# A change to a kernel

A Trainium2 kernel in Tile. Each change is traced through the code before it is run; then its result is given, and at the end why.

## The inputs

From the reference program:

~~~python
D_MODEL = 1024
BATCH = 1
SEQ = 512
DEPTH = 1
DEC_BATCH = 8
DEC_SEQ = 4
PAST_LEN = 2048
PAGE_SIZE = 128
MIX_W = D_MODEL
ATT_W = MIX_W // 2
HG_W = MIX_W - ATT_W
ATT_DH = 64
ATT_H = ATT_W // ATT_DH
DIL_PATTERNS = ((128, 1), (512, 4), (2048, 16))
MAX_WINDOW = 2048
Q_BLOCK = 128
HG_DK = 128
HG_H = HG_W // HG_DK
HG_DV = HG_W // HG_H
HG_CHUNK = 64
N_MEM = 256
X_H = 4
X_DH = 128
X_W = X_H * X_DH
D_FF = 2816
CONV_W = 3
EPS = 1e-6
IN_COLS = 3 * ATT_W + 4 * HG_W
IN_SPLITS = (ATT_W, 2 * ATT_W, 3 * ATT_W, 3 * ATT_W + HG_W, 3 * ATT_W + 2 * HG_W, 3 * ATT_W + 3 * HG_W)
kernel_name = 'hymba_hgrn2_dilated_decoder_step'
_drawn_inputs = setup_inputs
def setup_inputs(seed: int = 0) -> dict:
    key = jax.random.key(seed)
    ks = iter(jax.random.split(key, 40))
    nrm = lambda shape, scale=1.0: jax.random.normal(next(ks), shape, jnp.float32) * scale
    gain = lambda shape: 1.0 + 0.02 * jax.random.normal(next(ks), shape, jnp.float32)
    win_buf = min(MAX_WINDOW, PAST_LEN)
    return {
        'x_prompt': nrm((BATCH, SEQ, D_MODEL)),
        'x_sample': nrm((DEC_BATCH, DEC_SEQ, D_MODEL)),
        'cache_win_k': nrm((DEPTH, DEC_BATCH, win_buf, ATT_H, ATT_DH)),
        'cache_win_v': nrm((DEPTH, DEC_BATCH, win_buf, ATT_H, ATT_DH)),
        'state_hgrn': nrm((DEPTH, DEC_BATCH, HG_H, HG_DK, HG_DV), 0.1),
        'state_ffn_conv': nrm((DEPTH, DEC_BATCH, CONV_W - 1, D_FF)),
        'cache_mem_k': nrm((DEPTH, DEC_BATCH, N_MEM, X_H, X_DH)),
        'cache_mem_v': nrm((DEPTH, DEC_BATCH, N_MEM, X_H, X_DH)),
        'mem_prompt': nrm((BATCH, N_MEM, D_MODEL)),
        'hg_lb_logits': nrm((DEPTH + 1, HG_W)),
        'norm_mix': gain((DEPTH, D_MODEL)),
        'w_in': nrm((DEPTH, D_MODEL, IN_COLS), D_MODEL ** -0.5),
        'att_out_norm': gain((DEPTH, ATT_W)),
        'hg_out_norm': gain((DEPTH, HG_W)),
        'w_out': nrm((DEPTH, MIX_W, D_MODEL), MIX_W ** -0.5),
        'norm_cross': gain((DEPTH, D_MODEL)),
        'norm_mem': gain((DEPTH, D_MODEL)),
        'w_cq': nrm((DEPTH, D_MODEL, X_W), D_MODEL ** -0.5),
        'w_ck': nrm((DEPTH, D_MODEL, X_W), D_MODEL ** -0.5),
        'w_cv': nrm((DEPTH, D_MODEL, X_W), D_MODEL ** -0.5),
        'w_co': nrm((DEPTH, X_W, D_MODEL), X_W ** -0.5),
        'norm_ffn': gain((DEPTH, D_MODEL)),
        'w_gate': nrm((DEPTH, D_MODEL, D_FF), D_MODEL ** -0.5),
        'w_up': nrm((DEPTH, D_MODEL, D_FF), D_MODEL ** -0.5),
        'conv_w': nrm((DEPTH, CONV_W, D_FF), CONV_W ** -0.5),
        'conv_b': nrm((DEPTH, D_FF), 0.01),
        'w_down': nrm((DEPTH, D_FF, D_MODEL), D_FF ** -0.5),
        'norm_final': gain((D_MODEL,)),
    }
def setup_inputs(seed=0):
    import zlib
    import numpy as np
    out = dict(_drawn_inputs(seed))
    spreads = {}
    factors = {'att_out_norm': 4.812,
     'hg_out_norm': 8.0,
     'norm_cross': 8.0,
     'norm_mem': 2.866,
     'norm_ffn': 7.433,
     'conv_b': 34.638,
     'norm_final': 30.057}
    for name, (base, spread) in spreads.items():
        noise = np.random.default_rng([zlib.crc32(name.encode()), seed]).standard_normal(out[name].shape)
        drawn = base * np.exp(spread * noise) if base else spread * noise
        out[name] = __import__('jax').numpy.asarray(drawn.astype(out[name].dtype))
    for name, factor in factors.items():
        out[name] = (out[name] * factor).astype(out[name].dtype)
    return out
~~~

## The kernel

This version passes the check below. Parts that the changes do not touch are left out, as marked.

~~~python
import math
from contextlib import ExitStack
import numpy as np
import concourse.bass as bass
import concourse.tile as tile
from concourse import mybir
from concourse._compat import with_exitstack
F32 = mybir.dt.float32
F32R = mybir.dt.float32r
AF = mybir.ActivationFunctionType
ALU = mybir.AluOpType
AX = mybir.AxisListType
D = 1024
SEQ = 512
NB = 8
TS = 4
NS = NB * TS
N = SEQ + NS
KT = D // 128
PAST = 2048
NMEM = 256
DFF = 2816
FT = DFF // 128
EPS = 1e-6
NH = 8
XH = 4
# ... lines 27 to 31 left out
LEVELS = (1, 2, 4, 8, 16, 32, 64)
FW = 564
NA = 59
ROWS = [16 * i + j for i in range(96) for j in range(TS)] + list(range(1536, 2048))
NR = len(ROWS)
# ... lines 37 to 43 stand in the diff
NCK = NR // 128
VEC_COLS = {}
CST_COLS = {}
def _span(table, name, n):
    at = sum(b - a for a, b in table.values())
    table[name] = (at, at + n)
for _n, _c in (("norm_mix", KT), ("norm_cross", KT), ("norm_mem", KT), ("norm_ffn", KT), ("norm_final", KT),
               ("att_out_norm", 4), ("hg_out_norm", 4), ("lb0", 4), ("lb1", 4), ("conv_w0", FT), ("conv_w1", FT),
               ("conv_w2", FT), ("conv_b", FT)):
# ... lines 53 to 59 stand in the diff
def _counts(d):
    d = np.asarray(d)
    return (((d >= 0) & (d <= 128)).astype(np.int64) + ((d >= 0) & (d <= 512) & (d % 4 == 0))
# ... lines 63 to 66 left out
def _constants():
    c = np.zeros((128, NCST), np.float32)
    def put(name, a):
        lo, hi = CST_COLS[name]
        c[:a.shape[0], lo:hi] = a.reshape(a.shape[0], hi - lo)
# ... lines 72 to 81 left out
    rows = np.array(ROWS)
# ... lines 83 to 99 left out
    put("mask_b", np.stack([level(w) for w in (0, 1, 2)], 1).astype(np.float32))
    put("mask_s", np.stack([level(w) for w in (0, 1, 2)], 1).astype(np.float32))
    put("batch", ((p[:32, None] // TS) == np.arange(NB)[None, :]).astype(np.float32))
    put("h8", (h[:, None] == np.arange(8)[None, :]).astype(np.float32))
# ... lines 104 to 109 stand in the diff
    def __init__(self):
        self.live = []
    def add(self, gen):
        self.live.append(gen)
        return gen
    def pump(self):
        for g in list(self.live):
            if next(g, self) is self:
                self.live.remove(g)
    def drain(self, *gens):
        while any(g in self.live for g in gens):
            self.pump()
@with_exitstack
def tile_decoder_step(ctx: ExitStack, tc: tile.TileContext, xT, memT, kwT, vw, s0, conv_in, mkT, mv, vecs, cst,
# ... lines 124 to 126 left out
    one = ctx.enter_context(tc.tile_pool(name="one", bufs=1))
    act = ctx.enter_context(tc.tile_pool(name="act", bufs=1))
    wgt = ctx.enter_context(tc.tile_pool(name="wgt", bufs=1))
    strm_ctx = ExitStack()
# ... lines 131 to 138 stand in the diff
        return one.tile([128, n], F32, tag=f"small{n}", name=name, bufs=16)
    def PD(name):
        return psum.tile([128, 512], F32, tag="dense", name=name, bufs=2)
    def PX(name):
        return psum.tile([128, 512], F32, tag="aux", name=name, bufs=5)
    def PDEC(name):
        return psum.tile([128, 512], F32, tag="dec", name=name, bufs=1)
    sides = Sides()
    evacs, pending = [], []
    def flush():
        while evacs:
            evacs.pop(0)()
        while pending:
            pending.pop(0)()
    def step():
        flush()
        sides.pump()
# ... lines 156 to 160 left out
    def V(name, i=0):
        return vec[:, VEC_COLS[name][0] + i:VEC_COLS[name][0] + i + 1]
    def C(name):
        return cs[:, CST_COLS[name][0]:CST_COLS[name][1]]
    specs = [w_in[p] for p in range(4)]
    for what, i in MIX_ORDER:
# ... lines 167 to 173 stand in the diff
                specs += [w_up[j], w_gate[j]]
        else:
            specs += [w_down[m][:, 128 * k0:128 * k1] for m in range(KT)]
    class Weights:
        def __init__(self):
            self.raw, self.hl, self.i = {}, {}, 0
        def load(self, i):
            if i < len(specs) and i not in self.raw:
                src = specs[i]
                if len(src.shape) == 2:
                    src = src.rearrange("p (k c) -> p k c", c=128)
# ... lines 185 to 187 left out
                if src.shape[2] != 128:
                    dst = dst.rearrange("p k c -> p (k c)").rearrange("p (k c) -> p k c", c=src.shape[2])
                nc.sync.dma_start(dst, src)
                self.raw[i] = (t, k)
# ... lines 192 to 202 stand in the diff
            return self.hl[self.i]
        def advance(self):
            self.load(self.i + 1)
            self.load(self.i + 2)
            self.load(self.i + 3)
            self.split(self.i + 1)
            self.i += 1
    ws = Weights()
# ... lines 211 to 231 left out
    class Stream:
        def __init__(self):
            self.tiles, self.i, self.n = [], 0, 0
        def load(self):
            if self.n < len(streams):
                src, w = streams[self.n]
                t = strm.tile([128, 4, 256], F32, tag="st", name=f"st{self.n}", bufs=AHEAD)
# ... lines 239 to 241 left out
        def take(self):
            t = self.tiles[self.i]
            self.i += 1
# ... lines 245 to 275 stand in the diff
        nc.vector.scalar_tensor_tensor(lo, src, g, hi.bitcast(F32), op0=ALU.mult, op1=ALU.subtract)
        return hi, lo
    def split_into(hl, src, g, c0, c1):
        hi, lo = (t[:, c0:c1] for t in hl)
        nc.scalar.activation(hi, src, AF.Copy, scale=g)
        nc.vector.scalar_tensor_tensor(lo, src, g, hi.bitcast(F32), op0=ALU.mult, op1=ALU.subtract)
    def split_plain(src, name):
        hi, lo = R(f"{name}h"), R(f"{name}l")
# ... lines 284 to 293 stand in the diff
            nc.scalar.activation(r[:, n0:n0 + m], ps[:, :m], AF.Ln, bias=eps, scale=1.0 / width)
            nc.scalar.activation(r[:, n0:n0 + m], r[:, n0:n0 + m], AF.Exp, scale=-0.5)
    def at_once(gen):
        for _ in gen:
            pass
# ... lines 299 to 314 stand in the diff
    for i in range(KT):
        nc.sync.dma_start(xin[i][:, :N], xT[128 * i:128 * i + 128, :])
        if i == 3:
            ws.load(1)
    mid = CST_COLS["dist"][0]
    nc.sync.dma_start(cs[:, :mid], cst[:, :mid])
    ws.load(2)
    nc.sync.dma_start(cs[:, mid:], cst[:, mid:])
    for _ in range(AHEAD):
# ... lines 324 to 335 stand in the diff
            if scale is None:
                nc.vector.tensor_tensor(out[:, n0:n0 + n], ps[:, :n], r_mix[:, n0:n0 + n], op=ALU.mult)
            else:
                nc.vector.scalar_tensor_tensor(out[:, n0:n0 + n], ps[:, :n], scale, r_mix[:, n0:n0 + n],
                                               op0=ALU.mult, op1=ALU.mult)
        dense(xs, name, evac, after=(lambda: after(out)) if after else None)
        return out
    def by_token(src, name):
        ps = PX(f"pst_{name}")
        for c in range(4):
            nc.tensor.transpose(ps[:, 128 * c:128 * c + 128], src[:, 128 * c:128 * c + 128], C("ident"))
        return ps
    def by_token_s(src, name):
        ps = PX(f"pss_{name}")
        nc.tensor.matmul(ps[:NS, :128], src[:, SEQ:N], C("ident"), start=True, stop=True)
# ... lines 351 to 355 left out
    dbias = C("dbias")
    def fill_qbd(p, q):
        for hh in range(2):
            rows = slice(64 * hh, 64 * hh + 64)
# ... lines 360 to 368 stand in the diff
            s = strm.tile([128, NR + NS], F32, tag="ds", name=f"ds{g}", bufs=2)
            mx = small(f"dmx{g}", 2)
            for hf in range(2):
                ps = PDEC(f"psd{g}{hf}")
                n = HALF + (NS if hf else 0)
                for p in range(4):
                    for qu in range(2):
                        kt = stream.take()
                        for b in range(4):
                            nc.tensor.matmul(ps[32 * b:32 * b + 32, QUART * qu:QUART * qu + QUART],
                                             qbd[:, 4 * g + b, p, :], kt[:, b, :QUART], start=p == 0 and qu == 0,
                                             stop=p == 3, skip_group_check=True)
                        stream.load()
                        if hf and qu:
# ... lines 383 to 390 stand in the diff
                                               op1=ALU.max, accum_out=mx[:, hf:hf + 1])
                if hf:
                    m2 = small(f"dm2{g}")
                    nc.vector.tensor_tensor_reduce(s[:, NR:], ps[:, HALF:n], dbias[:, NR + NS * g:NR + NS * g + NS],
                                                   1.0, NEG, op0=ALU.add, op1=ALU.max, accum_out=m2)
            m1, den = small(f"dm1{g}"), small(f"dden{g}")
# ... lines 397 to 403 left out
        for g in range(2):
# ... lines 405 to 412 left out
                        nc.tensor.transpose(ps[:, 128 * c:128 * c + 128], s[:, 128 * ck:128 * ck + 128], C("ident"))
                    else:
                        nc.tensor.transpose(ps[:NS, 128 * c:128 * c + 128], s[:, NR:NR + NS], C("ident"))
# ... lines 416 to 423 left out
            po = PDEC(f"psdo{g}")
            for ck in range(NCK):
                for fh in range(2):
                    vs = stream.take()
                    for b in range(4):
                        at = 128 * (ck % 4) + 32 * b
                        nc.tensor.matmul(po[32 * b:32 * b + 32, 256 * fh:256 * fh + 256],
# ... lines 431 to 441 stand in the diff
    def own_blocks(out, ps):
        nc.vector.tensor_tensor(out[:, :512].rearrange("p (h d) -> p h d", h=8),
                                ps.rearrange("p (h d) -> p h d", h=8),
                                C("h8")[:, :, None].to_broadcast([128, 8, 64]), op=ALU.mult)
    def decode_finish(out):
        oms = []
        for g in range(2):
            po = PX(f"psdn{g}")
            for b in range(4):
                nc.tensor.matmul(po[32 * b:32 * b + 32, :], pnew[g][:, 32 * b:32 * b + 32], vnew, start=True, stop=True)
            om = A(f"domn{g}")
            own_blocks(om, po)
            oms.append(om)
        yield
        px = PX("psds")
        for g in range(2):
            for p in range(4):
                at = slice(32 * p + 16 * g, 32 * p + 16 * g + 16)
                for i, om in enumerate((om_old[g], oms[g])):
                    nc.tensor.matmul(px[:, at], om[:, 128 * p:128 * p + 128], C("sel8"), start=i == 0, stop=i == 1)
        yield
        nc.scalar.copy(attS, px[:, :128].rearrange("p (q n) -> p q n", q=4))
        flat = attS.rearrange("p q n -> p (q n)")
# ... lines 465 to 471 stand in the diff
    def prompt_attention(p, q, k, v):
        pst = by_token(v, f"v{p}")
# ... lines 474 to 479 left out
        for hh in range(2):
            nc.vector.scalar_tensor_tensor(bias[hh][:, :512], C("dist"), -(2.0 ** -(2 * p + hh + 1)), C("lnc"),
                                           op0=ALU.mult, op1=ALU.add)
        po = PX(f"psO{p}")
        S, P, T, PT = {}, {}, {}, {}
# ... lines 485 to 491 left out
        def softmax(qb):
            nk = 128 * qb + 128
            for hh in range(2):
                pt = P[qb, hh] = A(f"P{p}{qb}{hh}")
                mx, den = small(f"mx{p}{qb}{hh}"), small(f"den{p}{qb}{hh}")
# ... lines 497 to 499 left out
                nc.scalar.activation(pt[:, :nk], pt[:, :nk], AF.Exp, bias=mx, accum_out=den)
                P[qb, hh, "den"] = den
        def normalise(qb):
            nk = 128 * qb + 128
# ... lines 504 to 511 stand in the diff
                for kt in range(qb + 1):
                    sl = slice(128 * kt, 128 * kt + 128)
                    nc.tensor.transpose(T[qb, hh][:, sl], P[qb, hh][:, sl], C("ident"))
        def keep(qb):
            nk = 128 * qb + 128
# ... lines 517 to 534 left out
            yield
        att, sq, r = A(f"att{p}"), A(f"asq{p}"), A(f"ar{p}")
# ... lines 537 to 543 stand in the diff
    lbt = one.tile([128, 4, 4], F32, name="lbt")
    l0 = vec[:, VEC_COLS["lb0"][0]:VEC_COLS["lb0"][1]]
# ... lines 546 to 557 left out
    mixed = [None] * 8
    def hgrn(h, f, q, gt, held):
        sq_, sg_ = A(f"hqs{h}"), A(f"hgs{h}")
# ... lines 561 to 568 left out
        G = A(f"hG{h}")
# ... lines 570 to 584 left out
        def level_ops(w):
            n = N if w <= 2 else SEQ
            def half(t, i):
                return t[:, :n].rearrange("p (b s w) -> p b s w", s=2, w=w)[:, :, i, :]
# ... lines 589 to 597 stand in the diff
            last = half(f, 0)[:, :, w - 1:w].to_broadcast([128, nb, w])
            nc.vector.tensor_tensor(half(f, 1), half(f, 1), last, op=ALU.mult)
            return kq
        def level_products(w, kq):
# ... lines 602 to 622 left out
        kq = level_ops(1)
# ... lines 624 to 628 left out
        ats = sml[:NS, 256:352]
# ... lines 630 to 652 left out
        pst = by_token(v, f"hv{h}")
# ... lines 654 to 658 left out
        st = [A(f"hst{h}{i}", [128, 4, 128]) for i in range(2)]
# ... lines 660 to 665 left out
        vs = sml[:NS, 0:128]
# ... lines 667 to 688 left out
        S = A(f"hS{h}")
        nc.vector.tensor_copy(S[:, :128], U[:, :128])
        for c in range(1, 4):
# ... lines 692 to 703 stand in the diff
            sl = slice(128 * c, 128 * c + 128)
            nc.tensor.matmul(po[:, sl], vtok[:, sl], AT[:, c, :], start=True, stop=c == 0)
# ... lines 706 to 714 stand in the diff
            yield
            for j in range(4):
                b = 4 * i + j
                nc.vector.scalar_tensor_tensor(st[i][:, j, :], st[i][:, j, :], ftots[:, b:b + 1],
                                               pu[:, 128 * j:128 * j + 128], op0=ALU.mult, op1=ALU.add)
        yield from hgrn_norm(h, o, gt)
        for i in range(2):
            nc.sync.dma_start(ss_out[4 * i:4 * i + 4, h].rearrange("b k v -> k b v"), st[i])
    def hgrn_norm(h, o, gt):
        sq = A(f"hsq{h}")
        nc.scalar.activation(sq[:, :N], o[:, :N], AF.Square)
# ... lines 726 to 738 stand in the diff
            nc.sync.dma_start(kT_out[128 * p:128 * p + 128, :], k[:, :N])
            nc.gpsimd.tensor_copy(knew[:, p, :], k[:, SEQ:N])
        kT.append(proj_in(f"k{p}", after=after))
    def project_v(p):
        def after(v):
            nc.sync.dma_start(vT_out[128 * p:128 * p + 128, :], v[:, :N])
            prompts.append(sides.add(prompt_attention(p, qT[p], kT[p], v)))
        proj_in(f"v{p}", after=after)
    def project_hgrn(h):
        held = {}
        f = proj_in(f"hf{h}")
        q = proj_in(f"hq{h}")
        proj_in(f"hg{h}", after=lambda gt: hg.append(sides.add(hgrn(h, f, q, gt, held))))
# ... lines 752 to 757 stand in the diff
                decode = sides.add(decode_attention())
        elif what == "v":
# ... lines 760 to 790 stand in the diff
            nc.scalar.activation(dst, dst, AF.Exp, scale=-0.5)
        yield
    sides.add(at_once(mem_norm()))
    mk = [A(f"mk{i}", [128, 2, NMEM]) for i in range(2)]
    mvt = [A(f"mvt{t}") for t in range(2)]
    for h in range(XH):
        def evac(ps, n0, n, h=h):
            nc.vector.tensor_tensor(mk[h // 2][:, h % 2, :], ps[:, :NMEM], r_mem[:, :NMEM], op=ALU.mult)
            if h % 2:
                i = h // 2
                nc.sync.dma_start(mkT_out[256 * i:256 * i + 256, :].rearrange("(h p) n -> p h n", p=128), mk[i])
# ... lines 802 to 808 stand in the diff
            for t in range(2):
                tok = slice(128 * t, 128 * t + 128)
                for j, (a, b) in enumerate(((xh, hi), (xl, hi), (xh, lo))):
                    nc.tensor.matmul(pcv[t], a[:, tok], b[:, cols], start=(c == 0 and i == 0 and j == 0),
                                     stop=(c == 3 and i == 1 and j == 2))
            if i == 0:
                ws.advance()
            step()
# ... lines 817 to 824 stand in the diff
        nc.sync.dma_start(xt[:, :N], xT[128 * m:128 * m + 128, :])
        x.append(xt)
    def add_to(m):
# ... lines 828 to 842 stand in the diff
    def split_psum(h, ps, c0, c1):
        hi, lo = (t[:, c0:c1] for t in co_hl[h])
        nc.scalar.copy(hi, ps)
        nc.vector.tensor_tensor(lo, ps, hi.bitcast(F32), op=ALU.subtract)
    def softmax_exp(ps, pt, name):
        mx, den = small(f"cmx{name}", 2), small(f"cden{name}", 2)
        nc.vector.tensor_reduce(mx, ps.rearrange("p (a n) -> p a n", a=2), axis=AX.X, op=ALU.max, negate=True)
        for a in range(2):
            sl = slice(256 * a, 256 * a + 256)
            nc.scalar.activation(pt[:, sl], ps[:, sl], AF.Exp, bias=mx[:, a:a + 1], accum_out=den[:, a:a + 1])
        return den
    def softmax_scale(pt, den):
        nc.vector.reciprocal(den, den)
        for a, eng in ((0, nc.vector), (1, nc.gpsimd)):
            sl = slice(256 * a, 256 * a + 256)
            eng.tensor_scalar(pt[:, sl], pt[:, sl], den[:, a:a + 1], None, op0=ALU.mult)
    pss = PDEC("ps_cs")
    def cross_sample_scores(h):
        for g in range(2):
            kt = stream.take()
            for b in range(4):
                nc.tensor.matmul(pss[32 * b:32 * b + 32, 256 * g:256 * g + 256], cqbd[:, 4 * g + b, h, :],
                                 kt[:, b, :], start=g == 0 and h == 0, stop=h == 3, skip_group_check=True)
            stream.load()
    def cross_sample():
        spt = A("csp")
        den = softmax_exp(pss, spt, "s")
# ... lines 870 to 872 left out
        pts = []
# ... lines 874 to 900 left out
        for g in range(2):
            for h in range(XH):
                at = 32 * h + 16 * g
                nc.tensor.matmul(pcs[:, at:at + 16], oms[g][:, 128 * h:128 * h + 128], C("sel4"), start=True,
                                 stop=True)
# ... lines 906 to 970 stand in the diff
    nc.sync.dma_start(cst_in, conv_in)
    last2 = ffn.tile([128, FT, 18], F32, name="last2")
    W = 560
    ssq3 = SumSq("final")
# ... lines 975 to 979 left out
    def ffn_up(j):
# ... lines 981 to 987 left out
        def evac(ps, n0, n):
            if n0 == 0:
                nc.vector.tensor_tensor(ug[:, 2:2 + n], ps[:, :n], r_ffn[:, :n], op=ALU.mult)
            else:
                nc.vector.tensor_tensor(ug[:, 2 + n0:2 + SEQ], ps[:, :SEQ - n0], r_ffn[:, n0:SEQ], op=ALU.mult)
                nc.vector.tensor_tensor(seg(ug)[:, :, 2:6], by_batch(ps[:, SEQ - n0:n]), by_batch(r_ffn[:, SEQ:N]),
                                        op=ALU.mult)
        def conv():
# ... lines 996 to 1004 left out
            nc.gpsimd.tensor_tensor(c[:, :W], c[:, :W], sg[:, :W], op=ALU.mult)
            nc.gpsimd.tensor_tensor(up[:, :SEQ], up[:, :SEQ], c[:, :SEQ], op=ALU.mult)
# ... lines 1007 to 1015 stand in the diff
        for m in range(KT):
            dense([hid[j] for j in range(k0, k1)], f"d{k0}_{m}", add_to(m),
                  after=(lambda m=m: ssq3.add(x[m][:, :N])) if k1 == FT else None)
    for what, k0, k1 in FFN_ORDER:
        if what == "up":
            for j in range(k0, k1):
                ffn_up(j)
        else:
            ffn_down(k0, k1)
# ... lines 1025 to 1031 stand in the diff
                                       op1=ALU.mult)
        nc.sync.dma_start(yT[128 * m:128 * m + 128, :], y[:, :N])
_OUTS = [("yT", (D, N)), ("kT_out", (512, N)), ("vT_out", (512, N)), ("st_out", (HGH, 128, 128)),
# ... lines 1035 to 1095 left out
~~~

## The check

Each version is built for the chip and then run in the instruction-level simulator with its race detector on. The run must end, and the outputs must be finite and agree with the reference within bounds. A version can fail by a data race, a semaphore race, a deadlock, NaN or inf, wrong values, a read of memory that it has not written, or a refusal by the build. The simulator fills memory that was never written with NaN and refuses most reads of bytes that still belong to an earlier tile. Tile gives a tile its slot at its first write; tiles of one tag take their slots in the order in which the code first writes them, while other ready work may be reordered; a deadlock over slots is found when the kernel is built.

## Change 1, to the kernel above

~~~diff
--- before.py
+++ after.py
@@ -37,7 +37,9 @@
 HALF = NR // 2
 QUART = NR // 4
 AHEAD = 5
-BEAT = (4, 5)
+CUTS = ((0, 256), (256, 288))
+CUT_A, CUT_B = slice(0, 256), slice(256, N)
+PACE = (1, 2)
 MIX_ORDER = (("k", 0), ("k", 1), ("k", 2), ("k", 3), ("h", 0), ("v", 0), ("h", 1), ("v", 1), ("h", 2), ("h", 3),
              ("v", 2), ("v", 3))
 WO_ORDER = (4, 5, 6, 0, 1, 7, 2, 3)
@@ -53,7 +55,7 @@
     _span(VEC_COLS, _n, _c)
 for _n, _c in (("ident", 128), ("ones", 128), ("blk64", 128), ("dist", 512), ("lnc", 512), ("dbias", NR + 2 * NS),
                ("mask_a", 96), ("mask_b", 96), ("mask_s", 96), ("batch", NB), ("h8", 8), ("h4", 4), ("sel8", 16),
-               ("sel4", 16)):
+               ("sel4", 16), ("sel32", 32), ("own", 2)):
     _span(CST_COLS, _n, _c)
 NVEC = max(b for _, b in VEC_COLS.values())
 NCST = max(b for _, b in CST_COLS.values())
@@ -104,6 +106,8 @@
     put("h4", (h[:, None] == np.arange(4)[None, :]).astype(np.float32))
     bt = (p // 32) * TS + t
     put("sel8", (bt[:, None] == np.arange(16)[None, :]).astype(np.float32))
+    put("sel32", (p[:, None] % 32 == np.arange(32)[None, :]).astype(np.float32))
+    put("own", ((p[:, None] % 32) // TS == 4 * np.arange(2)[None, :] + p[:, None] // 32).astype(np.float32))
     put("sel4", ((bt[:, None] == np.arange(16)[None, :]) & (h[:, None] < 4)).astype(np.float32))
     return c
 class Sides:
@@ -131,8 +135,8 @@
     strm = strm_ctx.enter_context(tc.tile_pool(name="strm", bufs=1))
     psum = ctx.enter_context(tc.tile_pool(name="psum", bufs=1, space=bass.MemoryType.PSUM))
     ctx.enter_context(tc.manual_schedule())
-    def A(name, shape=None):
-        return act.tile(shape or [128, FW], F32, tag="a", name=name, bufs=NA)
+    def A(name, shape=None, dt=F32):
+        return act.tile(shape or [128, FW], dt, tag="a", name=name, bufs=NA)
     def R(name):
         return act.tile([128, FW], F32R, tag="a", name=name, bufs=NA)[:, :N]
     def small(name, n=1):
@@ -167,7 +171,9 @@
         specs += [w_in[c + i] for c in {"k": (4,), "v": (8,), "h": (16, 12, 24, 20)}[what]]
     specs += [w_ck[i] for i in range(4)]
     specs += [w_cv[256 * i:256 * i + 256, :].rearrange("(k p) c -> p k c", p=128) for i in range(4)]
-    specs += [w_out[i] for i in range(8)] + [w_cq[i] for i in range(4)] + [w_co[i] for i in range(8)]
+    specs += [w_out[i] for i in range(8)]
+    resident = range(len(specs), len(specs) + 12)
+    specs += [w_cq[i] for i in range(4)] + [w_co[i] for i in range(8)]
     for what, k0, k1 in FFN_ORDER:
         if what == "up":
             for j in range(k0, k1):
@@ -192,11 +198,20 @@
         def split(self, i):
             if i < len(specs) and i not in self.hl:
                 raw, k = self.raw[i]
-                hi = wgt.tile([128, 8, 128], F32R, tag="whi", name=f"wh{i}", bufs=2)
-                lo = wgt.tile([128, 8, 128], F32R, tag="wlo", name=f"wl{i}", bufs=2)
-                nc.scalar.copy(hi[:, :k, :], raw[:, :k, :])
-                nc.vector.tensor_tensor(lo[:, :k, :], raw[:, :k, :], hi[:, :k, :].bitcast(F32), op=ALU.subtract)
-                self.hl[i] = (hi, lo)
+                self.hl[i] = []
+                if i in resident:
+                    tiles = [(A(f"wh{i}_{c}", [128, 4, 128], F32R), A(f"wl{i}_{c}", [128, 4, 128], F32R), c, c + 4)
+                             for c in range(0, k, 4)]
+                else:
+                    tiles = [(wgt.tile([128, 8, 128], F32R, tag="whi", name=f"wh{i}", bufs=2),
+                              wgt.tile([128, 8, 128], F32R, tag="wlo", name=f"wl{i}", bufs=2), 0, k)]
+                for hi, lo, k0, k1 in tiles:
+                    n = k1 - k0
+                    nc.scalar.copy(hi[:, :n, :], raw[:, k0:k1, :])
+                    nc.vector.tensor_tensor(lo[:, :n, :], raw[:, k0:k1, :], hi[:, :n, :].bitcast(F32),
+                                            op=ALU.subtract)
+                    self.hl[i] += [(hi[:, j, :], lo[:, j, :]) for j in range(n)]
+                self.whole = tiles
         def take(self):
             self.load(self.i)
             self.split(self.i)
@@ -245,31 +260,41 @@
             return t
     stream = Stream()
     def passes(ps, w, xs, n0, n, order, between):
-        hi, lo = w
         for at, i in enumerate(order):
-            xh, xl = xs[i]
+            (hi, lo), (xh, xl) = w[i], xs[i]
             for j, (a, b) in enumerate(((hi, xh), (hi, xl), (lo, xh))):
-                nc.tensor.matmul(ps[:, :n], a[:, i, :], b[:, n0:n0 + n], start=(at == 0 and j == 0),
+                nc.tensor.matmul(ps[:, :n], a, b[:, n0:n0 + n], start=(at == 0 and j == 0),
                                  stop=(at == len(order) - 1 and j == 2))
-            if at == len(order) // 2 - 1:
+            if at == (len(order) + 1) // 2 - 1:
                 between()
-    def dense(xs, name, evac, cuts=((0, 272), (272, 272)), after=None, order=None):
+    def half(w, xs, name, evac, cut, order=None, advance=True):
+        n0, n = cut
+        ps = PD(f"ps_{name}_{n0}")
+        def between():
+            while evacs:
+                evacs.pop(0)()
+            if advance:
+                ws.advance()
+            flush()
+            if len(xs) > 4:
+                sides.pump()
+        passes(ps, w, xs, n0, n, order or range(len(xs)), between)
+        evacs.append(lambda: evac(ps, n0, n))
+        sides.pump()
+    def dense(xs, name, evac, cuts=CUTS, after=None, order=None):
         w = ws.take()
-        for c, (n0, n) in enumerate(cuts):
-            ps = PD(f"ps_{name}_{n0}")
-            def between():
-                while evacs:
-                    evacs.pop(0)()
-                if c == 0:
-                    ws.advance()
-                flush()
-                if len(xs) > 4:
-                    sides.pump()
-            passes(ps, w, xs, n0, n, order or range(len(xs)), between)
-            evacs.append(lambda ps=ps, n0=n0, n=n: evac(ps, n0, n))
-            sides.pump()
+        for c, cut in enumerate(cuts):
+            half(w, xs, name, evac, cut, order, c == 0)
         if after is not None:
             pending.append(after)
+    def dense_by_half(xs, count, name, evac, after):
+        held = []
+        for c, cut in enumerate(CUTS):
+            for m in range(count):
+                if c == 0:
+                    held.append(ws.take())
+                half(held[m], xs, f"{name}{m}", lambda ps, n0, n, m=m: evac(m, ps, n0, n), cut, None, c == 0)
+                pending.append(lambda m=m, c=c: after(m, c))
     def split_scaled(src, g, name):
         hi, lo = R(f"{name}h"), R(f"{name}l")
         nc.scalar.activation(hi, src, AF.Copy, scale=g)
@@ -284,10 +309,8 @@
         nc.scalar.copy(hi, src)
         nc.vector.tensor_tensor(lo, src, hi.bitcast(F32), op=ALU.subtract)
         return hi, lo
-    def rsqrt_rows(acc, n, mat, width, r, name):
-        w = 272 if n == N else 512
-        for n0 in range(0, n, w):
-            m = min(w, n - n0)
+    def rsqrt_rows(acc, c0, c1, mat, width, r, name):
+        for n0, m in ((c0, c1 - c0),) if c1 - c0 <= 512 else CUTS:
             ps = PX(f"psr_{name}_{n0}")
             nc.tensor.matmul(ps[:, :m], mat, acc[:, n0:n0 + m], start=True, stop=True)
             yield
@@ -299,16 +322,16 @@
         yield from ()
     class SumSq:
         def __init__(self, name):
-            self.acc, self.name, self.i = A(f"acc_{name}"), name, 0
-        def add(self, src):
-            n = src.shape[1]
-            if self.i == 0:
-                nc.scalar.activation(self.acc[:, :n], src, AF.Square)
+            self.acc, self.name, self.seen = A(f"acc_{name}"), name, {}
+        def add(self, src, n0=0):
+            n = n0 + src.shape[1]
+            i = self.seen[n0] = self.seen.get(n0, -1) + 1
+            if i == 0:
+                nc.scalar.activation(self.acc[:, n0:n], src, AF.Square)
             else:
-                sq = A(f"sq_{self.name}_{self.i}")
-                nc.scalar.activation(sq[:, :n], src, AF.Square)
-                nc.vector.tensor_tensor(self.acc[:, :n], self.acc[:, :n], sq[:, :n], op=ALU.add)
-            self.i += 1
+                sq = A(f"sq_{self.name}_{n0}_{i}")
+                nc.scalar.activation(sq[:, n0:n], src, AF.Square)
+                nc.vector.tensor_tensor(self.acc[:, n0:n], self.acc[:, n0:n], sq[:, n0:n], op=ALU.add)
     nc.sync.dma_start(vec, vecs)
     xin = [A(f"x_{i}") for i in range(KT)]
     ws.load(0)
@@ -324,12 +347,26 @@
         stream.load()
     xs, ssq = [], SumSq("mix")
     for i in range(KT):
-        if i == 1:
+        xs.append(split_scaled(xin[i][:, :N], V("norm_mix", i), f"xm{i}"))
+        if i == 0:
             ws.split(0)
-        xs.append(split_scaled(xin[i][:, :N], V("norm_mix", i), f"xm{i}"))
-        ssq.add(xin[i][:, :N])
     r_mix = A("r_mix")
-    sides.add(at_once(rsqrt_rows(ssq.acc, N, C("ones"), D, r_mix, "mix")))
+    def mix_norm():
+        yield
+        part = A("acc_mix2")
+        for i in range(KT):
+            if i < 4:
+                ssq.add(xin[i][:, :N])
+            else:
+                sq = part if i == 4 else A(f"sq_mix_{i}")
+                nc.scalar.activation(sq[:, :N], xin[i][:, :N], AF.Square)
+                if i > 4:
+                    nc.gpsimd.tensor_tensor(part[:, :N], part[:, :N], sq[:, :N], op=ALU.add)
+        nc.vector.tensor_tensor(ssq.acc[:, :N], ssq.acc[:, :N], part[:, :N], op=ALU.add)
+        yield
+        for _ in rsqrt_rows(ssq.acc, 0, N, C("ones"), D, r_mix, "mix"):
+            pass
+    sides.add(mix_norm())
     def proj_in(name, scale=None, after=None):
         out = A(name)
         def evac(ps, n0, n):
@@ -360,9 +397,10 @@
             at = 8 * p + 4 * hh
             nc.gpsimd.tensor_copy(qbd[rows, :, p, at:at + 4], q[rows, SEQ:N].rearrange("p (b t) -> p b t", t=TS))
     beats = [0]
-    def beat():
+    def pace():
         beats[0] += 1
-        return beats[0] % BEAT[1] < BEAT[0]
+        for _ in range(PACE[beats[0] % len(PACE)]):
+            yield
     def decode_attention():
         dec_p = []
         for g in range(2):
@@ -383,8 +421,7 @@
                             for b in range(4):
                                 nc.tensor.matmul(ps[32 * b:32 * b + 32, HALF:n], qbd[:, 4 * g + b, p, :],
                                                  knew[:, p, :], start=False, stop=p == 3, skip_group_check=True)
-                        if beat():
-                            yield
+                        yield from pace()
                 yield
                 nc.vector.tensor_tensor_reduce(s[:, HALF * hf:HALF * hf + HALF], ps[:, :HALF],
                                                dbias[:, HALF * hf:HALF * hf + HALF], 1.0, NEG, op0=ALU.add,
@@ -431,11 +468,13 @@
                                          pts[ck // 4][:, at:at + 32], vs[:, b, :], start=ck == 0 and fh == 0,
                                          stop=ck == NCK - 1, skip_group_check=True)
                     stream.load()
-                    if beat():
-                        yield
+                    yield from pace()
             yield
             own_blocks(om_old[g], po)
             nc.vector.tensor_copy(pnew[g], pts[1][:NS, 384:512])
+        while None in mixed[:4]:
+            yield
+        yield from decode_finish(mixed)
     om_old = [A(f"dom{g}") for g in range(2)]
     pnew = [one.tile([NS, 128], F32, name=f"pnew{g}") for g in range(2)]
     attS = one.tile([128, 4, NS], F32, name="attS")
@@ -465,7 +504,7 @@
         sq, r = A("dsq"), A("dr")
         nc.scalar.activation(sq[:, :128], flat, AF.Square)
         yield
-        yield from rsqrt_rows(sq, 128, C("blk64"), 64, r, "attS")
+        yield from rsqrt_rows(sq, 0, 128, C("blk64"), 64, r, "attS")
         nc.vector.tensor_tensor(flat, flat, r[:, :128], op=ALU.mult)
         for p in range(4):
             split_into(out[p], attS[:, p, :], V("att_out_norm", p), SEQ, N)
@@ -504,8 +543,7 @@
             for hh in range(2):
                 den = P[qb, hh, "den"]
                 nc.vector.reciprocal(den, den)
-                eng = nc.vector if hh else nc.gpsimd
-                eng.tensor_scalar(P[qb, hh][:, :nk], P[qb, hh][:, :nk], den, None, op0=ALU.mult)
+                nc.vector.tensor_scalar(P[qb, hh][:, :nk], P[qb, hh][:, :nk], den, None, op0=ALU.mult)
         def turn(qb):
             for hh in range(2):
                 T[qb, hh] = PX(f"psT{p}{qb}{hh}")
@@ -537,7 +575,7 @@
         nc.scalar.copy(att[:, :SEQ], po)
         nc.scalar.activation(sq[:, :SEQ], po, AF.Square)
         yield
-        yield from rsqrt_rows(sq, SEQ, C("blk64"), 64, r, f"att{p}")
+        yield from rsqrt_rows(sq, 0, SEQ, C("blk64"), 64, r, f"att{p}")
         nc.vector.tensor_tensor(att[:, :SEQ], att[:, :SEQ], r[:, :SEQ], op=ALU.mult)
         mixed[p] = (R(f"am{p}h"), R(f"am{p}l"))
         split_into(mixed[p], att[:, :SEQ], V("att_out_norm", p), 0, SEQ)
@@ -589,9 +627,9 @@
             kq = A(f"kq{h}_{w}")
             nb = n // (2 * w)
             if w == 1:
-                nc.gpsimd.tensor_copy(half(kq, 0), half(k, 0))
+                nc.vector.tensor_copy(half(kq, 0), half(k, 0))
             else:
-                nc.gpsimd.tensor_tensor(half(kq, 0), half(k, 0), half(G, 0), op=ALU.mult)
+                nc.vector.tensor_tensor(half(kq, 0), half(k, 0), half(G, 0), op=ALU.mult)
             nc.vector.tensor_tensor(half(kq, 1), half(q, 1), half(f, 1), op=ALU.mult)
             last = half(f, 1)[:, :, w - 1:w].to_broadcast([128, nb, w])
             nc.gpsimd.tensor_tensor(half(G, 0), half(G, 0), last, op=ALU.mult)
@@ -692,12 +730,15 @@
             sl = slice(128 * c, 128 * c + 128)
             nc.vector.scalar_tensor_tensor(S[:, sl], S[:, 128 * c - 128:128 * c], ftot[:, c:c + 1], U[:, sl],
                                            op0=ALU.mult, op1=ALU.add)
-        pos = PX(f"psos{h}")
-        nc.tensor.matmul(pos[:, :NS], vs, ats[:, :32], start=True, stop=False, skip_group_check=True)
-        for b in range(NB):
-            nc.tensor.matmul(pos[:, 4 * b:4 * b + 4], st[b // 4][:, b % 4, :], q[:, SEQ + 4 * b:SEQ + 4 * b + 4],
-                             start=False, stop=b == NB - 1, skip_group_check=True)
-        yield
+        pin = PX(f"psin{h}")
+        for i in range(2):
+            for j in range(4):
+                nc.tensor.matmul(pin[32 * j:32 * j + 32, 128 * i:128 * i + 128], q[:, SEQ:N], st[i][:, j, :],
+                                 start=True, stop=True)
+        yield
+        inter = A(f"hin{h}", [128, 2, 128])
+        nc.vector.tensor_tensor(inter, pin[:, :256].rearrange("p (g v) -> p g v", g=2),
+                                C("own")[:, :, None].to_broadcast([128, 2, 128]), op=ALU.mult)
         nc.sync.dma_start(st_out[h], S[:, 384:512])
         po = PX(f"pso{h}")
         for c in range(4):
@@ -706,9 +747,14 @@
             if c:
                 nc.tensor.matmul(po[:, sl], S[:, 128 * c - 128:128 * c], q[:, sl], start=False, stop=True)
         o = A(f"ho{h}")
+        yield
+        nc.scalar.copy(o[:, :SEQ], po)
+        pos = PX(f"psos{h}")
+        nc.tensor.matmul(pos[:, :NS], vs, ats[:, :32], start=True, stop=False)
+        for i in range(2):
+            nc.tensor.matmul(pos[:, :NS], inter[:, i, :], C("sel32"), start=False, stop=i == 1)
+        yield
         nc.scalar.copy(o[:, SEQ:N], pos[:, :NS])
-        yield
-        nc.scalar.copy(o[:, :SEQ], po)
         for i in range(2):
             pu = PX(f"psu{h}{i}")
             nc.tensor.matmul(pu, ks, vm[i][:NS].rearrange("p b v -> p (b v)"), start=True, stop=True)
@@ -726,13 +772,32 @@
         nc.vector.tensor_tensor(o[:, :N], o[:, :N], gt[:, :N], op=ALU.mult)
         r = A(f"hr{h}")
         yield
-        yield from rsqrt_rows(sq, N, C("ones"), 128, r, f"hg{h}")
+        yield from rsqrt_rows(sq, 0, N, C("ones"), 128, r, f"hg{h}")
         nc.vector.tensor_tensor(o[:, :N], o[:, :N], r[:, :N], op=ALU.mult)
         mixed[4 + h] = split_plain(o[:, :N], f"om{h}")
     sides.add(lower_bound())
     qT = []
     for p in range(4):
         qT.append(proj_in(f"q{p}", 64.0 ** -0.5, after=lambda q, p=p: fill_qbd(p, q)))
+    mems, mem_acc = [], []
+    def memory_in():
+        acc = SumSq("mem")
+        mem_acc.append(acc.acc)
+        mraw = []
+        for i in range(4):
+            m = A(f"mem{i}")
+            nc.sync.dma_start(m[:, :512].rearrange("p (a n) -> p a n", a=2),
+                              memT[256 * i:256 * i + 256, :].rearrange("(a p) n -> p a n", p=128))
+            mraw.append(m)
+            yield
+        for i in range(4):
+            m, hi_lo = mraw[i], (R(f"mmh{i}"), R(f"mml{i}"))
+            for a in range(2):
+                cut = slice(256 * a, 256 * a + 256)
+                split_into(hi_lo, m[:, cut], V("norm_mem", 2 * i + a), 256 * a, 256 * a + 256)
+                mems.append(tuple(t[:, cut] for t in hi_lo))
+                acc.add(m[:, cut])
+                yield
     kT, prompts, hg = [], [], []
     def project_k(p):
         def after(k):
@@ -752,6 +817,8 @@
         proj_in(f"hv{h}", after=lambda v: held.update(v=v))
     decode = None
     for what, i in MIX_ORDER:
+        if what == "h" and i == 3:
+            mem_side = sides.add(memory_in())
         if what == "k":
             project_k(i)
             if decode is None:
@@ -760,31 +827,14 @@
             project_v(i)
         else:
             project_hgrn(i)
-    mems, acc = [], SumSq("mem")
-    mem_hl = [(R(f"mmh{i}"), R(f"mml{i}")) for i in range(4)]
-    mraw = []
-    for i in range(4):
-        m = A(f"mem{i}")
-        nc.sync.dma_start(m[:, :512].rearrange("p (a n) -> p a n", a=2),
-                          memT[256 * i:256 * i + 256, :].rearrange("(a p) n -> p a n", p=128))
-        mraw.append(m)
-    for i in range(4):
-        m = mraw[i]
-        for a in range(2):
-            k = 2 * i + a
-            src, cut = m[:, 256 * a:256 * a + 256], slice(256 * a, 256 * a + 256)
-            hi, lo = mem_hl[i][0][:, cut], mem_hl[i][1][:, cut]
-            nc.scalar.activation(hi, src, AF.Copy, scale=V("norm_mem", k))
-            nc.vector.scalar_tensor_tensor(lo, src, V("norm_mem", k), hi.bitcast(F32), op0=ALU.mult, op1=ALU.subtract)
-            mems.append((hi, lo))
-            acc.add(src)
+    sides.drain(mem_side)
     r_mem = A("r_mem")
     r_tok = one.tile([128, 4], F32, name="r_tok")
     def mem_norm():
         ps = PX("psr_mem")
-        nc.tensor.matmul(ps[:, :NMEM], C("ones"), acc.acc[:, :NMEM], start=True, stop=True)
+        nc.tensor.matmul(ps[:, :NMEM], C("ones"), mem_acc[0][:, :NMEM], start=True, stop=True)
         for t in range(2):
-            nc.tensor.matmul(ps[:, NMEM + 2 * t:NMEM + 2 * t + 2], acc.acc[:, 128 * t:128 * t + 128],
+            nc.tensor.matmul(ps[:, NMEM + 2 * t:NMEM + 2 * t + 2], mem_acc[0][:, 128 * t:128 * t + 128],
                              C("ones")[:, :2], start=True, stop=True)
         for dst, src in ((r_mem[:, :NMEM], ps[:, :NMEM]), (r_tok, ps[:, NMEM:NMEM + 4])):
             nc.scalar.activation(dst, src, AF.Ln, bias=eps, scale=1.0 / D)
@@ -802,7 +852,8 @@
         dense(mems, f"ck{h}", evac, cuts=((0, NMEM),))
     pcv = [PD(f"ps_cv{t}") for t in range(2)]
     for c in range(4):
-        hi, lo = (t.rearrange("p k c -> p (k c)") for t in ws.take())
+        ws.take()
+        hi, lo = (t.rearrange("p k c -> p (k c)") for t in ws.whole[0][:2])
         for i in range(2):
             xh, xl = mems[2 * c + i]
             cols = slice(512 * i, 512 * i + 512)
@@ -817,8 +868,7 @@
     for t in range(2):
         nc.vector.tensor_scalar(mvt[t][:, :512], pcv[t], r_tok[:, 2 * t:2 * t + 1], None, op0=ALU.mult)
         nc.sync.dma_start(mv_out[128 * t:128 * t + 128, :], mvt[t][:, :512])
-    sides.drain(decode, *prompts)
-    sides.drain(sides.add(decode_finish(mixed)), *hg)
+    sides.drain(decode, *prompts, *hg)
     x = []
     for m in range(KT):
         xt = A(f"xr{m}")
@@ -828,15 +878,27 @@
         def evac(ps, n0, n):
             nc.vector.tensor_tensor(x[m][:, n0:n0 + n], x[m][:, n0:n0 + n], ps[:, :n], op=ALU.add)
         return evac
-    ssq, cx = SumSq("cross"), []
-    def after_out(m):
-        cx.append(split_scaled(x[m][:, :N], V("norm_cross", m), f"cx{m}"))
-        ssq.add(x[m][:, :N])
+    class NextNorm:
+        def __init__(self, gain, name):
+            self.gain, self.name, self.ssq, self.r = gain, name, SumSq(name), A(f"r_{name}")
+            self.hl = [None] * KT
+        def take(self, m, c):
+            n0, n = CUTS[c]
+            if self.hl[m] is None:
+                self.hl[m] = (R(f"{self.name}{m}h"), R(f"{self.name}{m}l"))
+            split_into(self.hl[m], x[m][:, n0:n0 + n], V(self.gain, m), n0, n0 + n)
+            self.ssq.add(x[m][:, n0:n0 + n], n0)
+        def rows(self, c):
+            n0, n = CUTS[c]
+            return at_once(rsqrt_rows(self.ssq.acc, n0, n0 + n, C("ones"), D, self.r, self.name))
+    cross_in = NextNorm("norm_cross", "cx")
     for m in range(KT):
-        dense(mixed, f"wo{m}", add_to(m), after=lambda m=m: after_out(m), order=WO_ORDER)
+        dense(mixed, f"wo{m}", lambda ps, n0, n, m=m: (add_to(m)(ps, n0, n), cross_in.take(m, int(n0 > 0))),
+              order=WO_ORDER)
     flush()
-    r_cross = A("r_cross")
-    sides.add(at_once(rsqrt_rows(ssq.acc, N, C("ones"), D, r_cross, "cross")))
+    r_cross = cross_in.r
+    sides.add(cross_in.rows(0))
+    sides.add(cross_in.rows(1))
     cqbd = one.tile([128, NB, 4, 32], F32, tag="qbd", name="qbd_mem", bufs=1)
     nc.gpsimd.memset(cqbd, 0.0)
     co_hl = [(R(f"coh{h}"), R(f"col{h}")) for h in range(XH)]
@@ -906,65 +968,64 @@
         yield
         for h in range(XH):
             split_psum(h, pcs[:, 32 * h:32 * h + 32], SEQ, N)
-    def cross_prompt(h, cq):
-        Ps, dens, ps = [], [], []
-        for half in range(2):
-            ps.append(PX(f"ps_cp{h}{half}"))
+    def cross_prompt(h, part):
+        ps = PX(f"ps_cp{h}{part}")
+        for a in range(2):
+            qb = 2 * part + a
+            nc.tensor.matmul(ps[:, 256 * a:256 * a + 256], cqT[h][:, 128 * qb:128 * qb + 128],
+                             mk[h // 2][:, h % 2, :], start=True, stop=True)
+        if part:
+            cross_sample_scores(h)
+        yield
+        pt = A(f"cp{h}{part}")
+        den = softmax_exp(ps, pt, f"{h}{part}")
+        yield
+        softmax_scale(pt, den)
+        yield
+        pst = PX(f"ps_cpt{h}{part}")
+        for c in range(2):
             for a in range(2):
-                qb = 2 * half + a
-                nc.tensor.matmul(ps[half][:, 256 * a:256 * a + 256], cq[:, 128 * qb:128 * qb + 128],
-                                 mk[h // 2][:, h % 2, :], start=True, stop=True)
-        cross_sample_scores(h)
-        yield
-        for half in range(2):
-            pt = A(f"cp{h}{half}")
-            dens.append(softmax_exp(ps[half], pt, f"{h}{half}"))
-            Ps.append(pt)
-        yield
-        for half in range(2):
-            softmax_scale(Ps[half], dens[half])
-        yield
-        pts = []
+                nc.tensor.transpose(pst[:, 256 * c + 128 * a:256 * c + 128 * a + 128],
+                                    pt[:, 256 * a + 128 * c:256 * a + 128 * c + 128], C("ident"))
+        yield
+        ptt = A(f"cpt{h}{part}")
+        if part:
+            nc.vector.tensor_copy(ptt[:, :512], pst)
+        else:
+            nc.scalar.copy(ptt[:, :512], pst)
+        yield
+        po = PX(f"ps_cpo{h}{part}")
         for c in range(2):
-            pst = PX(f"ps_cpt{h}{c}")
-            for qb in range(4):
-                at = 256 * (qb % 2) + 128 * c
-                nc.tensor.transpose(pst[:, 128 * qb:128 * qb + 128], Ps[qb // 2][:, at:at + 128], C("ident"))
-            pt = A(f"cpt{h}{c}")
-            if c:
-                nc.vector.tensor_copy(pt[:, :512], pst)
-            else:
-                nc.scalar.copy(pt[:, :512], pst)
-            pts.append(pt)
-        yield
-        po = PX(f"ps_cpo{h}")
-        for c in range(2):
-            nc.tensor.matmul(po, mvt[c][:, 128 * h:128 * h + 128], pts[c][:, :512], start=c == 0, stop=c == 1)
-        yield
-        split_psum(h, po, 0, SEQ)
-    cross = []
-    for h in range(XH):
-        cq = A(f"cq{h}")
-        def evac(ps, n0, n, cq=cq):
-            nc.vector.scalar_tensor_tensor(cq[:, n0:n0 + n], ps[:, :n], 128.0 ** -0.5, r_cross[:, n0:n0 + n],
-                                           op0=ALU.mult, op1=ALU.mult)
-        def after(h=h, cq=cq):
-            nc.gpsimd.tensor_copy(cqbd[:, :, h, 4 * h:4 * h + 4], cq[:, SEQ:N].rearrange("p (b t) -> p b t", t=TS))
-            cross.append(sides.add(cross_prompt(h, cq)))
-        dense(cx, f"cq{h}", evac, after=after)
+            nc.tensor.matmul(po[:, :256], mvt[c][:, 128 * h:128 * h + 128], ptt[:, 256 * c:256 * c + 256],
+                             start=c == 0, stop=c == 1)
+        yield
+        split_psum(h, po[:, :256], 256 * part, 256 * part + 256)
+    cross = [[], []]
+    cqT = [A(f"cq{h}") for h in range(XH)]
+    def cq_evac(h, ps, n0, n):
+        nc.vector.scalar_tensor_tensor(cqT[h][:, n0:n0 + n], ps[:, :n], 128.0 ** -0.5, r_cross[:, n0:n0 + n],
+                                       op0=ALU.mult, op1=ALU.mult)
+    def cq_after(h, c):
+        if c:
+            nc.gpsimd.tensor_copy(cqbd[:, :, h, 4 * h:4 * h + 4],
+                                  cqT[h][:, SEQ:N].rearrange("p (b t) -> p b t", t=TS))
+        cross[c].append(sides.add(cross_prompt(h, c)))
+    dense_by_half(cross_in.hl, XH, "cq", cq_evac, cq_after)
     flush()
     sides.pump()
-    cross.append(sides.add(cross_sample()))
-    sides.drain(*cross)
-    ssq2, ux = SumSq("ffn"), []
-    def after_co(m):
-        ux.append(split_scaled(x[m][:, :N], V("norm_ffn", m), f"ux{m}"))
-        ssq2.add(x[m][:, :N])
-    for m in range(KT):
-        dense(co_hl, f"co{m}", add_to(m), after=lambda m=m: after_co(m))
+    cross[1].append(sides.add(cross_sample()))
+    sides.drain(*cross[0])
+    ffn_in = NextNorm("norm_ffn", "ux")
+    def co_after(m, c):
+        ffn_in.take(m, c)
+        if m == KT - 1:
+            flush()
+            sides.add(ffn_in.rows(c))
+            if c == 0:
+                sides.drain(*cross[1])
+    dense_by_half(co_hl, KT, "co", lambda m, ps, n0, n: add_to(m)(ps, n0, n), co_after)
     flush()
-    r_ffn = A("r_ffn")
-    sides.add(at_once(rsqrt_rows(ssq2.acc, N, C("ones"), D, r_ffn, "ffn")))
+    r_ffn, ux = ffn_in.r, ffn_in.hl
     strm_ctx.close()
     ffn = ctx.enter_context(tc.tile_pool(name="ffn", bufs=1))
     cst_in = ffn.tile([128, FT, 16], F32, name="conv_state")
@@ -1007,9 +1068,8 @@
             nc.gpsimd.tensor_tensor(by_batch(up[:, SEQ:N]), by_batch(up[:, SEQ:N]), seg(c)[:, :, 0:4], op=ALU.mult)
             sides.add(finish())
         def finish():
-            yield
-            yield
-            yield
+            for _ in range(6):
+                yield
             hid[j] = split_plain(up[:, :N], f"h{j}")
         dense(ux, f"g{j}", evac, after=conv)
     def ffn_down(k0, k1):
@@ -1025,7 +1085,7 @@
     flush()
     nc.sync.dma_start(conv_out, last2)
     r_fin = A("r_fin")
-    sides.drain(sides.add(rsqrt_rows(ssq3.acc, N, C("ones"), D, r_fin, "final")))
+    sides.drain(sides.add(rsqrt_rows(ssq3.acc, 0, N, C("ones"), D, r_fin, "final")))
     for m in range(KT):
         y = A(f"y{m}")
         nc.vector.scalar_tensor_tensor(y[:, :N], x[m][:, :N], V("norm_final", m), r_fin[:, :N], op0=ALU.mult,
~~~

### Trace

**Step 1. Hunks in order.**
- `CUTS`, `PACE`: dense column cuts become 256 and 288.
- `sel32`, `own`: 34 new constant columns.
- `A` takes a dtype. `resident` names the 12 specs of `w_cq` and `w_co`, whose splits go to tag "a".
- `split` fills `hl[i]` with per-k pairs and sets `whole`.
- `half`, `dense`, `dense_by_half`: evacuations and side pumps are restructured over tag "dense".
- `rsqrt_rows` takes c0 and c1. `SumSq` keeps a count per offset.
- `mix_norm`: the input sum of squares and `r_mix` move into a side generator.
- `pace`: new yields in decode. `decode_finish` runs inside decode.
- Prompt and hgrn: engine moves, plus new `pin`, `inter` and `pos` products.
- `memory_in`: the memory load becomes a side.
- `NextNorm`, `cross_prompt(h, part)`, `cq` and `co` by half; `finish` yields six times.

**Step 2. Cuts.** 0..256 and 256..544 cover N = 544. A piece of 288 fp32 is 1152 bytes, inside one 2 KiB bank. In `ffn_up` the second cut writes `ug[:, 258:514]` from `ps[:, :256]`, then takes `ps[:, 256:288]` as the 32 sample tokens. The indices agree.

**Step 3. Weights.** For k = 8, a resident spec makes chunks 0..4 and 4..8, each with a hi and a lo of [128, 4, 128], 2048 bytes in a slot of at least 2256 bytes. For k = 4 there is one chunk. `passes` reads `w[i]` as a pair for i = 0..7, so `(hi, lo)` matches. Can `ws.whole` belong to another spec in the `w_cv` loop? `ws.advance()` splits i+1 and sets `whole` to the next spec. The following `take()` is for that same spec, and nothing else is split in between. For the first one, the split comes from the last `ck` dense's advance. It closes.

**Step 4. When is `r_mix` first written, against its first read?** The generator reads:

`yield` / accumulate over eight `xin` / `yield` / `for _ in rsqrt_rows(ssq.acc, 0, N, C("ones"), D, r_mix, "mix")`.

`sides.add` only appends. Each `pump` calls `next(g, self)` once on every live generator. Next 1 therefore stops at the first bare `yield` with nothing emitted. Next 2 emits the squares and sums and stops at the second `yield`. Next 3 emits the ones matmul, the Ln and the Exp that write `r_mix`. The inner yields of `rsqrt_rows` are swallowed by the `for`, so no more nexts are needed.

**Step 5. Pumps up to the first evacuation, by hand.** The first dense after the add is `q0`, with eight xs.
- Half c = 0, cut (0, 256): after at = (8+1)//2 - 1 = 3, `between` runs. `evacs` is empty; `ws.advance()` and `flush()` run; then `if len(xs) > 4: sides.pump()` gives next 1.
- After at = 7: `evacs.append(lambda: evac(ps, n0, n))`, then `sides.pump()` gives next 2. Sums are emitted; `r_mix` is still untouched.
- Half c = 1, cut (256, 288): four k-steps of matmuls, then `between`. Its first statement is `while evacs: evacs.pop(0)()`.

That pop runs `evac(ps, 0, 256)` for `q0`. Its scale is 64 ** -0.5, so it emits `nc.vector.scalar_tensor_tensor(out[:, n0:n0 + n], ps[:, :n], scale, r_mix[:, n0:n0 + n], ...)`. Only later in the same `between` does the pump give next 3, which writes `r_mix`.

**Step 6. Can another pump come between?** The printed candidates are `step()`, which this dense does not call, and `drain`, first called after the mix loop. `fill_qbd` is a pending after-action and runs later. `sides.add(lower_bound())` only appends. `ws.load`, `ws.split` and `stream.load` issue DMAs and copies as printed, with a few of their lines left out. Before the change, `at_once` made the whole rsqrt run in next 1, ahead of this pop. Now the reader precedes the writer by one pump.

**Step 7. What does the machine see?** Tile derives dependencies from the traced order of accesses. The read of `r_mix[:, 0:256]` has no earlier write to wait on; the later Exp is ordered after it as a write-after-read. `r_mix` has no slot yet, because the slot comes with the first write. No schedule can repair this, since the later write of `r_mix` is ordered after this read. The bytes read are unwritten, or belong to an earlier tile of tag "a". That is a certain fault, and it is reached in the first projection.

**Step 8. hgrn samples.** `pin[32j:32j+32, 128i:128i+128]` holds the q of 32 tokens times the state of batch 4i+j. `own` keeps rows where token//4 = 4g + p//32, and `sel32` sums the four quadrants back to tokens. Each `pin` product is a single start/stop group, so the clearing of written-bits, which the Trainium skill's PSUM page gives as a whole bank by quadrant, drops no partial sum and leaves the data. The arithmetic is right.

**Step 9. Cross reads in `co`.** `co_after(7, 0)` drains `cross[1]`, but it runs in the `between` of (c = 1, m = 0). By then the matmuls of i = 0 and 1 have already been emitted on `co_hl[0]` and `co_hl[1]`, columns 256..544. Are those columns written by then? `cross_prompt` has six yields, so it ends on next 7. `cross[1][3]` gets one pump before `co` and eight during c = 0, so it is done. `cross_sample` gets only the eight, and its yields stand partly in left-out lines. Whether columns 512..544 are written in time is not decided by the printed lines.

**Step 10. Slots of tag "a".** In `co`, near the end of c = 0, the live tiles are x 8, weights 16, `co_hl` 8, `ux` 14, and a few temporaries, about 50 of 59. In the mix phase `memory_in` now overlaps `xs`, adding up to 13. The hgrn and prompt tiles that would complete that total are in left-out lines, so it stays open.

**Step 11. Weighing.** The `r_mix` read is certain on every schedule and is met in the first projection, before the possible late `cross_sample`. The forecast is a read of memory not yet written.

Verdict before the run: it reads memory that it has not written, or goes out of bounds (chance of passing: 6 in 100).

### Result

The version read memory that it had not written, or went out of bounds.

~~~text
RuntimeError: Attempt to read data for sbuf tensor r_mix_149 (id: 44) accessed memory that's uninitialized
~~~

## Trying a fix

Step 5 has the fault: the message's r_mix_149 is the r_mix that q0's first evacuation reads one pump before next 3 writes it. Dropping mix_norm's leading yield makes that next 2. Step 9's possible late cross_sample is mended too, by draining in co_after(6, 0).

~~~diff
--- before.py
+++ after.py
@@ -353,5 +353,4 @@
     r_mix = A("r_mix")
     def mix_norm():
-        yield
         part = A("acc_mix2")
         for i in range(KT):
@@ -1019,9 +1018,9 @@
     def co_after(m, c):
         ffn_in.take(m, c)
+        if c == 0 and m == KT - 2:
+            sides.drain(*cross[1])
         if m == KT - 1:
             flush()
             sides.add(ffn_in.rows(c))
-            if c == 0:
-                sides.drain(*cross[1])
     dense_by_half(co_hl, KT, "co", lambda m, ps, n0, n: add_to(m)(ps, n0, n), co_after)
     flush()
~~~

The sums now come in q0's first pump and r_mix in its second, before the next between pops the evacuation. With the earlier drain in place, cross_sample has ended before any co matmul on columns 256 to 544. No tile is added. What remains is a second fault that the first one hid. Passing is more likely than not. Chance of passing: 72 in 100.

The patched version passed the check.

The pass confirms that one `yield` fewer cures the order, and it bears out the forecast. No second fault of the tag "a" slots or the aux banks showed in this check. It was not run on a chip. The norm's two ones matmuls are now emitted between the two halves of `q0`, where they wait for the sums. The earlier drain is sound by the emission order, but no run tested that hunk alone, so its need is not proven.

## Why change 1 failed

The order in which the code emits the two decides: Tile takes its dependencies from the traced order, so nothing makes an earlier-emitted read wait for a later Ln and Exp. The original dense had the same pop; there `at_once` finished the norm in one `next`, at the pump in the first half's `between`.

A chip would be harmed: it would scale the first 256 columns of `q0` by whatever bytes stood there (not run).

The trace in hindsight. The forecast was right, by the true cause. Steps 4 and 5 decided it with the pump count, which recounts correctly. Steps 9 and 10 rest partly on left-out lines and leave `cross_sample` and the tag "a" slots open. The patched version leaves the mix phase's overlap with `memory_in` in place, so its pass settles the slots there for this check.

To carry over. When a change turns a producer that finished in one pump into a generator with more yields, count the pumps up to the first deferred consumer and check that its pop does not come before the pump that emits the write.
